# A change to a kernel

A Trainium2 kernel in Tile for eight cores. Each change is traced through the code before it is run; then its result is given, and at the end why.

## The inputs

From the reference program:

~~~python
D_MODEL = 1024
BATCH = 1
SEQ = 1024
DEPTH = 1
HEAD_DIM = 64
A_GROUPS = 12
A_WIDTH = A_GROUPS * HEAD_DIM
A_CHUNK = 128
B_BLOCKS = 12
B_WIDTH = 768
B_BLOCK_DIM = B_WIDTH // B_BLOCKS
B_CONV = 4
RG_C = 8.0
C_HEADS = 12
C_WIDTH = C_HEADS * HEAD_DIM
C_CONFIGS = ((128, 1), (512, 4), (2048, 16))
ATT_BLOCK = 128
N_BUCKETS = 32
MAX_DISTANCE = 2048
N_BRANCH = 3
D_FF = 2816
FFN_CONV = 3
EPS = 1e-6
NEG_INF = -1e30
IN_COLS = 2 * A_WIDTH + 2 * B_WIDTH + 3 * C_WIDTH + N_BRANCH * D_MODEL
kernel_name = "hybrid_gated_parallel_mixers"
_first_inputs = setup_float32
~~~

The reference program's inputs, by name, type and shape, before any split over the cores:

~~~text
x: bfloat16 [1, 1024, 1024]
c: bfloat16 [1, 1024]
w_ada: bfloat16 [1, 1024, 6144]
b_ada: bfloat16 [1, 6144]
norm1: bfloat16 [1, 1024]
w_in: bfloat16 [1, 1024, 8448]
a_ln: bfloat16 [1, 768]
a_ws: bfloat16 [1, 12, 128, 128]
a_bs: bfloat16 [1, 12, 128]
b_conv_w: bfloat16 [1, 4, 768]
b_conv_b: bfloat16 [1, 768]
b_wa: bfloat16 [1, 12, 64, 64]
b_ba: bfloat16 [1, 768]
b_wx: bfloat16 [1, 12, 64, 64]
b_bx: bfloat16 [1, 768]
b_lam: bfloat16 [1, 768]
rel_table: bfloat16 [32, 12]
p_a: bfloat16 [1, 768, 1024]
p_b: bfloat16 [1, 768, 1024]
p_c: bfloat16 [1, 768, 1024]
w_out: bfloat16 [1, 1024, 1024]
norm2: bfloat16 [1, 1024]
f_wgate: bfloat16 [1, 1024, 2816]
f_wup: bfloat16 [1, 1024, 2816]
f_conv_w: bfloat16 [1, 3, 2816]
f_conv_b: bfloat16 [1, 2816]
f_wdown: bfloat16 [1, 2816, 1024]
final_norm: bfloat16 [1024]
~~~

## The kernel

This version passes the check below. Parts that the changes do not touch are left out, as marked.

~~~python
import math
import numpy as np
import ml_dtypes
import concourse.bass as bass
from concourse import mybir
BF = mybir.dt.bfloat16
F32 = mybir.dt.float32
AF = mybir.ActivationFunctionType
OP = mybir.AluOpType
C8 = ("core_a", "core_b", "hbm")
GROUPS = [list(range(8))]
EPS = 1e-6
U_LEN = 1152
def input_shard_spec():
    return {
        "x": (None, C8, None),
        "f_wgate": (None, None, C8),
        "f_wup": (None, None, C8),
        "f_conv_w": (None, None, C8),
        "f_conv_b": (None, C8),
    }
def _bucket(dist):
    max_exact = 16
    d = np.maximum(dist, 1).astype(np.float32)
    large = max_exact + (np.log(d / max_exact) / np.log(2048 / max_exact) * 16).astype(np.int32)
    large = np.minimum(large, 31)
    return np.where(dist < max_exact, dist, large).astype(np.int32)
# ... lines 28 to 51 left out
def kernel(tc, ins, outs):
# ... lines 53 to 56 left out
    u_d = nc.dram_tensor("u_scratch", [2, U_LEN], F32)
# ... lines 58 to 62 left out
    sy = nc.sync
    def after(dma, on):
        tc.add_manual_dep(dma.ins, on.ins.name, mybir.DependencyInfo(mybir.DependencyClass.Sync, mybir.DependencyReason.DATA), reason="hold back")
        return dma
    def bcast(dst, src, name, **pat):
        with tc.collective(replica_groups=GROUPS, shared_outs=[dst], sems=1, stream=name) as cc:
            (recv,) = cc.sems
            n = cc.remote_dma_broadcast_einops(dst, src, remote_sem=recv, **pat)
            cc.wait_inc(recv, n, acquire=[dst])
            return cc.last_trigger
    def a2a(dst, src, name):
        pat = "R p S f -> S p R f" if len(dst.shape) == 3 else "R p S b f -> S p R b f"
        return bcast(dst, src, name, rearrange=pat)
    def ag(dst, src, name):
        pat = "R p f -> S p R f" if len(dst.shape) == 3 else "R p b f -> S p R b f"
        return bcast(dst, src, name, repeat=pat)
    with tc.sbuf_pool(name="pers", bufs=1) as pers, \
# ... lines 80 to 83 left out
        def mm_tile(shape=(128, 512), dt=F32):
            return psm.tile(list(shape), dt, name="mm", tag="mm")
        def big_tile(shape, dt=F32):
            return pss.tile(list(shape), dt, name="sps", tag="s")
        tcount = [0]
        def t_tile(shape, dt=F32, i=None):
            if i is None:
                tcount[0] += 1
                i = tcount[0] % 2
            return pst.tile(list(shape), dt, name="tps", tag=f"t{i}")
        xo = pers.tile([128, 1024], BF, name="xo")
        sy.dma_start(xo[:], x[0, :, :])
        pidS = nc.sync.partition_id()
        con = pers.tile([128, 512], BF, name="con")
        nc.scalar.dma_start(con[:], main_d[:, :])
        nc.scalar.preload_act_table_set("natural_log_exp_and_others")
        cT = pers.tile([128, 8], BF, name="cT")
        nc.scalar.dma_start(cT[:], ins["c"][:, :].rearrange("o (p j) -> p (o j)", j=8))
        ident, tri, ones, flip = (con[:, i * 128:(i + 1) * 128] for i in range(4))
        vra = pers.tile([32, 128], BF, name="vra")
        vr = pers.tile([32, 128], BF, name="vr")
# ... lines 105 to 109 left out
        def head_col(base, slot):
            return (hpS * 128 + base + spare * (7424 + 128 * slot - base) + last_core * 384) % 8321
        bs = pers.tile([12, 128], BF, name="bs")
        vr2 = pers.tile([4, 384], BF, name="vr2")
        nc.vector.memset(vr2[:], 0.0)
        ind = pers.tile([12, 768], BF, name="ind")
# ... lines 116 to 119 left out
        mhalf = pers.tile([128, 8], F32, name="mhalf")
        nc.vector.memset(mhalf[:], -0.5)
        epsc = pers.tile([128, 1], F32, name="epsc")
        nc.vector.memset(epsc[:], EPS)
        vca = pers.tile([128, 32], F32, name="vca")
        vc = pers.tile([128, 32], F32, name="vc")
        vf = pers.tile([128, 3, 4], F32, name="vf")
        adaL = pers.tile([128, 6], F32, name="adaL")
        ada1 = pers.tile([128, 8, 2], F32, name="ada1")
        ada2 = pers.tile([128, 8, 4], F32, name="ada2")
# ... lines 130 to 132 left out
        s1 = pers.tile([128, 8], F32, name="s1")
        s2 = pers.tile([128, 8], F32, name="s2")
        g1h = pers.tile([128, 8], F32, name="g1h")
        sp4 = pers.tile([128, 2], F32, name="sp4")
        hb = pers.tile([128, 2], F32, name="hb")
        xTo = pers.tile([128, 8, 128], F32, name="xTo")
        wsT = pers.tile([128, 12, 128], BF, name="wsT")
        BB = pers.tile([128, 2, 1024], F32, name="BB", tag="BB")
        relx = pers.tile([36, 2], BF, name="relx")
        wab = pers.tile([128, 2, 64], BF, name="wab")
        aln = pers.tile([128, 768], BF, name="aln")
        qn = pers.tile([128, 1024], BF, name="qn", tag="QZ")
        wpf = pers.tile([128, 3 * 6 * 1024], BF, name="wpf")
        wp = wpf[:].rearrange("p (b k n) -> p b k n", b=3, k=6)
        wo = pers.tile([128, 8, 1024], BF, name="wo", tag="WO")
        wg = pers.tile([128, 8, 384], BF, name="wg")
        wu = pers.tile([128, 8, 352], BF, name="wu")
        bdst = pers.tile([128, 8, 128], BF, name="bdst")
        cdst = pers.tile([128, 8, 128], BF, name="cdst")
        tr = pers.tile([128, 2, 1024], F32, name="tr", tag="TM")
        vln = pers.tile([128, 768], BF, name="vln")
        oa = pers.tile([128, 768], BF, name="oa")
        oT = pers.tile([128, 2, 6, 128], BF, name="oT")
        st6 = pers.tile([128, 2, 6], F32, name="st6")
        mv = pers.tile([128, 2], F32, name="mv")
        ra = pers.tile([128, 1], F32, name="ra")
        x0 = pers.tile([128, 1], F32, name="x0")
        nc.vector.memset(relx[:], 1.0)
        with tc.sbuf_pool(name="ph1", bufs=1) as ph1:
            xnT = ph1.tile([128, 8, 1024], BF, name="xnT")
            wB = [ph1.tile([128, 8, 128], BF, name=f"wB{j}", tag=f"wB{j}") for j in range(4)]
            wT = ph1.tile([128, 8, 320], BF, name="wT")
            wG = ph1.tile([128, 8, 256], BF, name="wG")
            wsn = ph1.tile([128, 12, 128], BF, name="wsn")
            cond = ph1.tile([128, 8], BF, name="cond")
            with tc.sbuf_pool(name="ph0", bufs=1) as ph0:
                wada = ph0.tile([128, 8, 256], BF, name="wada")
                sy.dma_start(wada[:], w_ada[:, :, bass.ds(pidS * 256, 256)])
                xA = [ph0.tile([128, 8, 4, 128], BF, name=f"xA{i}") for i in range(2)]
                def load_b(j):
                    base = 1536 + 768 * j
                    return sy.dma_start(wB[j][:], w_in[:, :, bass.ds(hpS * 128 + base if j == 1 else head_col(base, {2: 0, 3: 1, 0: 2}[j]), 128)])
# ... lines 175 to 177 left out
                side = pers.tile([36, U_LEN], BF, name="side", tag="AD")
# ... lines 179 to 187 left out
                junk = ph0.tile([128, 1024], BF, name="junk")
                ssq = ph0.tile([128, 4], F32, name="ssq")
# ... lines 190 to 193 left out
                th = ph0.tile([128, 8], F32, name="th")
                nc.vector.tensor_scalar(th[:], cT[:], -80.0, None, op0=OP.max)
                nc.scalar.activation(th[:], th[:], AF.Exp, scale=-1.0)
                dg = ph0.tile([128, 128], BF, name="dg")
# ... lines 198 to 201 left out
                xT = ph0.tile([128, 8, 128], BF, name="xT")
                trig = []
                def spin(n):
                    dps = big_tile((128, 512))
                    for i in range(n):
                        nc.tensor.matmul(dps[:], lhsT=ident, rhs=xo[:, 0:512], start=True, stop=True)
# ... lines 208 to 232 left out
                us = pers.tile([2, U_LEN], F32, name="us", tag="GD")
# ... lines 234 to 254 left out
                def wpart(b, hf):
                    nm = ("p_a", "p_b", "p_c")[b]
                    return lambda: sy.dma_start(wp[:, b, 3 * hf:3 * hf + 3], ins[nm][0].rearrange("(k p) n -> p k n", p=128)[:, 3 * hf:3 * hf + 3])
                def wopart(hf):
                    return lambda: sy.dma_start(wo[:, 4 * hf:4 * hf + 4], ins["w_out"][0].rearrange("(k p) n -> p k n", p=128)[:, 4 * hf:4 * hf + 4])
                wada2 = []
                def load_ada2():
                    for j in range(4):
                        wada2.append(ph1.tile([128, 2, 512], BF, name=f"wadb{j}", tag=f"wB{j}"))
                        d = sy.dma_start(wada2[j][:], w_ada[:, 2 * j:2 * j + 2, bass.ds(pidS * 512 + 2048, 512)])
                    return d
# ... lines 266 to 275 left out
                def more(inst, n=1):
                    for _ in range(n):
                        if loads:
                            after(loads.pop(0)(), inst)
                def modulate(k):
                    src = xA[k // 4][:, :, k % 4, :]
                    dst = xnT[:, k, :].rearrange("p (r t) -> p r t", t=128)
                    if k % 4 == 2:
                        nc.scalar.activation(dst, src, AF.Identity, bias=SH1[:, k:k + 1], scale=s1[:, k:k + 1])
                    else:
                        nc.vector.tensor_scalar(dst, src, s1[:, k:k + 1], SH1[:, k:k + 1], op0=OP.mult, op1=OP.add)
                mx = ph1
                def proj(w, n):
                    ps = mm_tile()
                    for k in range(8):
                        nc.tensor.matmul(ps[:], lhsT=w[:, k, :], rhs=xnT[:, k, n * 512:(n + 1) * 512], start=k == 0, stop=k == 7)
                    return ps
                xp = mx.tile([128, 3 + 1024], BF, name="xp")
# ... lines 294 to 310 left out
                lm = ph0.tile([128, 4], F32, name="lm")
# ... lines 312 to 320 left out
            with tc.sbuf_pool(name="mix", bufs=1, reuse_waits="tile") as mx:
                xb = mx.tile([128, 1040], BF, name="xb", tag="xb")[:, 0:1024]
                c1 = mx.tile([128, 1024], F32, name="c1", tag="c1")
                av = mx.tile([128, 1024], F32, name="av", tag="av")
                c2, xi = tr[:, 0, :], tr[:, 1, :]
                kT = mx.tile([128, 1024], BF, name="kT")
                gb = mx.tile([128, 1024], BF, name="gb")
                asrc = mx.tile([128, 8, 192], BF, name="asrc")
                vv = mx.tile([128, 8, 130], BF, name="vv")
                bsrc = mx.tile([128, 8, 128], BF, name="bsrc")
                csrc = mx.tile([128, 8, 128], BF, name="csrc")
                gsrc = mx.tile([128, 8, 2, 128], BF, name="gsrc")
# ... lines 333 to 363 left out
                def gate(b, n, chunk):
                    ps = mm_tile()
                    for k in range(8):
                        nc.tensor.matmul(ps[:], lhsT=wG[:, k, b * 128:(b + 1) * 128], rhs=xnT[:, k, n * 512:(n + 1) * 512], start=k == 0, stop=k == 7)
                        if chunk and k % 2 == 1 and k < 7:
                            yield .53
                    i_ = (nc.scalar.activation(gsrc[:, 4 * n:4 * n + 4, b, :], ps[:].rearrange("p (s t) -> p s t", t=128), AF.Tanh, scale=0.5))
                    if b + n == 0:
                        more(i_)
                    yield .53
                nc.scalar.activation(c1[:], c1[:], AF.Sqrt)
                nc.scalar.preload_act_table_set("gelu_apprx_tanh_and_others")
                adst = pers.tile([128, 8, 192], BF, name="adst", tag="AD")
                gdst = pers.tile([128, 8, 2, 128], BF, name="gdst", tag="GD")
# ... lines 378 to 391 left out
                rqk = mx.tile([128, 2, 8, 128], BF, name="rqk", tag="av")
                rx = mx.tile([128, 8, 128], BF, name="rx", tag="c1")
                rv = mx.tile([128, 8, 130], BF, name="rv", tag="xb")
# ... lines 395 to 398 left out
                SP_, PB, PT, ST, OPS = {}, {}, {}, {}, {}
                at = tc.sbuf_pool(name="att", bufs=2)
                with at as at:
                    def S(grp):
                        for h in range(2):
                            SP_[h] = big_tile((128, 1024))
                        for q, qb in enumerate(grp):
                            for n in range(0, (qb + 1) * 128, 512):
                                e = min(n + 512, (qb + 1) * 128)
                                for h in range(2):
                                    r_ = slice(64 * h, 64 * h + 64)
                                    nc.tensor.matmul(SP_[h][:, 512 * q + n:512 * q + e], lhsT=qn[r_, qb * 128:(qb + 1) * 128], rhs=kT[r_, n:e], start=True, stop=True)
                    SBT = {}
                    def TT(grp, h):
                        if h == 0:
                            ST[grp] = at.tile([128, 2, 4], F32, name="st")
                        sb = SBT[h] = at.tile([128, 1024], F32, name="sb")
                        for q, qb in enumerate(grp):
                            c = slice(512 * q, 512 * q + (qb + 1) * 128)
                            nc.vector.tensor_tensor_reduce(sb[:, c], SP_[h][:, c], BB[:, h, 896 - qb * 128:1024], 1.0, 3e38, OP.add, OP.min, ST[grp][:, q, h:h + 1])
                    def E(grp, h):
                        pb = PB[h] = at.tile([128, 1024], BF, name=f"pb{h}", bufs=1)
                        for q, qb in enumerate(grp):
                            c = slice(512 * q, 512 * q + (qb + 1) * 128)
                            nc.scalar.activation(pb[:, c], SBT[h][:, c], AF.Exp, bias=ST[grp][:, q, h:h + 1], scale=-1.0)
                    def T(grp, h):
# ... lines 425 to 431 left out
                        pt = PT[h] = at.tile([128, 1024], BF, name=f"pt{h}", bufs=1)
                        w = i * 128
                        if h == 0:
                            more(nc.scalar.activation(pt[:, 0:w], tps[:, 0:w], AF.Copy), 2 if grp == order[0] else 1)
                        elif grp == (4,):
                            nc.scalar.activation(pt[:, 0:w], tps[:, 0:w], AF.Copy)
                        else:
                            nc.vector.tensor_copy(pt[:, 0:w], tps[:, 0:w])
                    def PV(grp):
                        nq = len(grp)
                        ops = t_tile((128, nq, 130), F32, 0)
                        for h in range(2):
                            i = 0
                            for q, qb in enumerate(grp):
                                for kb in range(qb + 1):
                                    nc.tensor.matmul(ops[:, q, 65 * h:65 * h + 65], lhsT=PT[h][:, i * 128:(i + 1) * 128], rhs=vv[:, kb, 65 * h:65 * h + 65], start=kb == 0, stop=kb == qb)
                                    i += 1
                        nc.vector.reciprocal(ST[grp][:, 0:nq, 2:4], ops[:, :, 0:130:129])
                        for q, qb in enumerate(grp):
                            nc.vector.tensor_tensor(csrc[:, qb, :].rearrange("p (h e) -> p h e", h=2), ops[:, q, 1:129].rearrange("p (h e) -> p h e", h=2),
                                                    ST[grp][:, q, 2:4].unsqueeze(2).broadcast_to([128, 2, 64]), op=OP.mult)
                    tm2 = []
                    sh2 = pers.tile([128, 8, 2], BF, name="sh2")
                    sh2f = pers.tile([128, 8], F32, name="sh2f")
                    bgu = pers.tile([128, 3, 2], F32, name="bgu")
                    gbias = pers.tile([128, 3], F32, name="gbias")
                    wsum = pers.tile([128, 3], F32, name="wsum")
                    fd = pers.tile([128, 8, 128], BF, name="fd")
                    def filler():
# ... lines 461 to 476 left out
                        for b, n in ((1, 1),):
                            for i, cost in enumerate(gate(b, n, True)):
                                next(steps, None)
                                yield cost
# ... lines 481 to 483 left out
                        for q in range(2):
                            ps = mm_tile((128, 768), BF)
                            for i in range(6):
                                nc.tensor.transpose(ps[:, i * 128:(i + 1) * 128], wsn[:, q * 6 + i, :], ident)
                            nc.scalar.activation(wsT[:, q * 6:q * 6 + 6, :], ps[:].rearrange("p (g t) -> p g t", t=128), AF.Copy)
                            yield .4
                        aps2 = mm_tile((128, 8))
                        for s in range(4):
                            for j in range(8):
                                nc.tensor.matmul(aps2[:, s:s + 1], lhsT=wada2[j // 2][:, j % 2, s * 128:(s + 1) * 128], rhs=cond[:, j:j + 1], start=j == 0, stop=j == 7)
                        nc.vector.tensor_tensor(adaL[:, 2:6], aps2[:, 0:4], vc[:, 18:22], op=OP.add)
                        ag(ada2[:], adaL[:, 2:6], "ada2")
                        yield .8
                        def mixer(i):
                            ps = mm_tile((128, 384))
                            nc.tensor.matmul(ps[:], lhsT=bs[:], rhs=ind[:, i * 384:(i + 1) * 384], start=True, stop=False)
                            for gg in range(6):
                                gi = i * 6 + gg
                                nc.tensor.matmul(ps[:, gg * 64:(gg + 1) * 64], lhsT=wsT[:, gi, :], rhs=vln[:, gi * 64:(gi + 1) * 64], start=False, stop=gg == 5)
                            nc.vector.tensor_tensor(oa[:, i * 384:(i + 1) * 384].rearrange("p (r c) -> p r c", c=96), ps[:].rearrange("p (r c) -> p r c", c=96), adst[:, 4 * i:4 * i + 4, 0:96], op=OP.mult)
                        mgt = pers.tile([128, 2, 8, 128], F32, name="mgt", tag="TM")
                        mixer(0)
                        yield .5
                        for b in (1, 0):
                            src = oT[:, 0] if b == 0 else bdst[:]
                            for c in range(4):
                                sl = slice(2 * c, 2 * c + 2)
                                ps = mm_tile((128, 2, 128))
                                for m in range(2):
                                    for k in range(6):
# ... lines 514 to 517 left out
                                yield .8
                                if b == 1 and c == 2:
                                    nc.vector.tensor_copy(sh2[:, :, 0], SH2)
                                    nc.vector.tensor_tensor(sh2f[:], SH2, sh2[:, :, 0], op=OP.subtract)
                                    nc.vector.tensor_copy(sh2[:, :, 1], sh2f[:])
                                    nc.vector.tensor_scalar(g1h[:], G1, 0.5, None, op0=OP.mult)
                                    nc.vector.scalar_tensor_tensor(s2[:], SC2, 1.0, vc[:, 8:16], op0=OP.add, op1=OP.mult)
                                    nc.vector.tensor_tensor(wsum[:], vf[:, :, 0], vf[:, :, 1], op=OP.add)
                                    nc.vector.tensor_tensor(wsum[:], wsum[:], vf[:, :, 2], op=OP.add)
                                    g.tensor_tensor(fd[:], ident.unsqueeze(1).broadcast_to([128, 8, 128]), vc[:, 0:8].unsqueeze(2).broadcast_to([128, 8, 128]), op=OP.mult)
                                if b == 0 and c == 1:
                                    gC = pers.tile([128, 8, 128], BF, name="gC", tag="AD")
                                    tm2.extend((gC, mgt))
                                    gv = gC[:].rearrange("p (r s) t -> p r s t", r=2)
                                    ps = t_tile((128, 2, 128), BF, 1)
                                    for r in range(2):
                                        nc.tensor.transpose(ps[:, r, :], rv[:, 6 + r, 1:129], ident)
                                    for slot, src_, sc in ((3, ps[:], 0.5), (0, rqk[:, 0, 6:8, ::-1], -4.0), (1, rqk[:, 1, 6:8, :], 0.5), (2, rx[:, 6:8, :], 0.5)):
                                        nc.scalar.activation(gv[:, :, slot, :], src_, AF.Tanh, scale=sc)
                                    yield .3
                                if b == 1 and c == 0:
                                    mixer(1)
                                    yield .5
                                if b == 1 and c == 1:
                                    to_channels(0, lambda j: oa[:, j * 128:(j + 1) * 128], ident)
                                    yield .4
                    def to_channels(i, src, perm):
                        ps = mm_tile((128, 768), BF)
                        for j in range(6):
                            nc.tensor.transpose(ps[:, j * 128:(j + 1) * 128], src(j), perm)
                        dst = oT[:, i].rearrange("p k t -> p (k t)")
                        if i == 0:
                            nc.vector.tensor_copy(dst, ps[:])
                        else:
                            nc.vector.tensor_copy(dst[:, 0:384], ps[:, 0:384])
                            nc.scalar.activation(dst[:, 384:768], ps[:, 384:768], AF.Copy)
                        return oT[:, i]
                    fl = filler()
                    credit = [0.0]
                    def fill(us):
                        credit[0] += us
                        while credit[0] > 0:
                            c = next(fl, None)
                            if c is None:
                                return
                            credit[0] -= c
                    order = [(7,), (6,), (5,), (4,), (3, 0), (2, 1)]
                    for t in range(8):
                        if t == 6:
                            S(order[0])
                            TT(order[0], 0)
                            TT(order[0], 1)
                        ps = (t_tile if t in (1, 2) else mm_tile)((128, 320))
                        for k in range(8):
                            nc.tensor.matmul(ps[:], lhsT=xnT[:, k, t * 128:(t + 1) * 128], rhs=wT[:, k, :], start=k == 0, stop=k == 7)
                        i_ = nc.scalar.activation(asrc[:, t, :], ps[:, 0:192], AF.Gelu_apprx_tanh)
                        nc.scalar.activation(vv[:, t, 1:129], ps[:, 192:320], AF.Copy)
                        if t == 3:
                            more(i_)
# ... lines 577 to 582 left out
                    quota = [2.3, 2.2, 2.1, 2.0, 1.8, 1.4]
                    for i, qb in enumerate(order):
                        nx = order[i + 1] if i + 1 < len(order) else None
                        if nx is not None:
                            S(nx)
# ... lines 588 to 600 left out
                        PV(qb)
                    trc = a2a(cdst[:], csrc[:], "C")
                    bps = big_tile((128, 3, 2, 2))
                    nc.vector.memset(bps[:], 0.0)
                    fill(99)
                    gC, mgt = tm2
                    while loads:
                        more(last)
        with tc.sbuf_pool(name="ph2", bufs=1, reuse_waits="tile") as p2:
            mg = mgt[:, 0]
            tm = mgt[:, 1]
            mgb = p2.tile([128, 8, 128], BF, name="mgb")
            g.tensor_copy(wg[:, :, 352:384], wu[:, :, 320:352])
            def shift_part(ts):
                for t in ts:
                    pw = (128, 128, 96)[t]
                    for wi, wt in enumerate((wg, wu)):
                        for k in range(8):
                            nc.tensor.matmul(bps[0:pw, t, wi, :], lhsT=wt[:, k, t * 128:t * 128 + pw], rhs=sh2[:, k, :], start=k == 0, stop=k == 7)
            wd = p2.tile([128, 3, 8, 1024], BF, name="wd")
            wdr = ins["f_wdown"][0].rearrange("(r c) n -> c r n", r=8)
            def load_wd(t, on):
                pw = (128, 128, 96)[t]
                for q in range(2):
                    after(sy.dma_start(wd[0:pw, t, 4 * q:4 * q + 4], wdr[t * 128:t * 128 + pw, 4 * q:4 * q + 4]), on)
            load_wd(0, trc)
            shift_part((0,))
            src = oT[:, 1]
            for hf in range(2):
                ps = (t_tile if hf else mm_tile)((128, 384), BF)
                for j in range(3):
                    nc.tensor.transpose(ps[:, j * 128:(j + 1) * 128], cdst[:, 3 * hf + j, :], flip)
                dst = src[:, 3 * hf:3 * hf + 3].rearrange("p k t -> p (k t)")
                if hf == 0:
                    nc.vector.tensor_copy(dst, ps[:])
                else:
                    nc.scalar.activation(dst, ps[:], AF.Copy)
            shift_part((1,))
            def ctile(c):
                return (mm_tile if c % 2 == 0 else t_tile)((128, 2, 128))
            for c in range(4):
                ps = ctile(c)
                sl = slice(2 * c, 2 * c + 2)
                for m in range(2):
                    for k in range(6):
                        nc.tensor.matmul(ps[:, m, :], lhsT=wp[:, 2, k, (2 * c + m) * 128:(2 * c + m + 1) * 128], rhs=src[:, k, :], start=k == 0, stop=k == 5)
                nc.vector.scalar_tensor_tensor(tm[:, sl, :], gC[:, 2 * c:2 * c + 2, :], 1.0, ps[:], op0=OP.add, op1=OP.mult)
                nc.vector.tensor_tensor(mgb[:, sl, :], mg[:, sl, :], tm[:, sl, :], op=OP.add)
            x1T = pers.tile([128, 8, 128], F32, name="x1T", tag="BB")
            xn2 = wpf[:, 0:8192].rearrange("p (c r f) -> p c r f", c=4, r=8)
            r2b = p2.tile([128, 8, 128], F32, name="r2b")
            sq = p2.tile([128, 8, 128], BF, name="sq")
            ys = p2.tile([128, 8, 128], BF, name="ys")
            nc.scalar.preload_act_table_set("natural_log_exp_and_others")
            def wout(ps, c, m, ks):
                mm = 2 * c + m
                for k in ks:
                    nc.tensor.matmul(ps[:, m, :], lhsT=wo[:, k, mm * 128:(mm + 1) * 128], rhs=mgb[:, k, :], start=m == 0 and k == 0, stop=m == 1 and k == 7)
            for c in range(4):
                if c == 0:
                    wps = [ctile(0), ctile(1)]
                    for cc, m, ks in ((0, 0, range(6)), (0, 1, range(6)), (1, 0, range(6)), (0, 0, (6, 7)), (0, 1, (6, 7)), (1, 0, (6, 7)), (1, 1, range(8))):
                        wout(wps[cc], cc, m, ks)
                elif c > 1:
                    wps.append(ctile(c))
                    for m in range(2):
                        wout(wps[c], c, m, range(8))
                ps = wps[c]
                for m in range(2):
                    mm = 2 * c + m
                    nc.vector.scalar_tensor_tensor(x1T[:, mm, :], ps[:, m, :], g1h[:, mm:mm + 1], xTo[:, mm, :], op0=OP.mult, op1=OP.add)
                    if m == 0:
                        nc.scalar.activation(ys[:, mm, :], x1T[:, mm, :], AF.Copy, scale=s2[:, mm:mm + 1])
                    else:
                        nc.vector.tensor_scalar(ys[:, mm, :], x1T[:, mm, :], s2[:, mm:mm + 1], None, op0=OP.mult)
                ag(xn2[:, c], ys[:, 2 * c:2 * c + 2, :].rearrange("p k t -> p (k t)"), f"Y{c}")
                nc.scalar.activation(sq[:, 2 * c:2 * c + 2, :], x1T[:, 2 * c:2 * c + 2, :], AF.Square)
            shift_part((2,))
            nc.vector.tensor_copy(bgu[:], bps[:, :, :, 0])
            nc.vector.tensor_tensor(bgu[:], bgu[:], bps[:, :, :, 1], op=OP.add)
            nc.vector.tensor_tensor(wsum[:], wsum[:], bgu[:, :, 0], op=OP.mult)
            nc.vector.tensor_tensor(gbias[:], wsum[:], vf[:, :, 3], op=OP.add)
            with tc.sbuf_pool(name="ffn", bufs=2) as fp:
                PW = (128, 128, 96)
                units = [(t, n) for t in (0, 2, 1) for n in range(2)]
                hdst, hsrc, gps = [], [], []
                for t in range(3):
                    hsrc.append(p2.tile([128, 8, 128], BF, name=f"hs{t}"))
                    hdst.append(p2.tile([128, 8, 128], BF, name=f"hd{t}"))
                    gps.append(fp.tile([128, 2 + 1024], BF, name=f"gp{t}", bufs=1))
                nc.gpsimd.memset(hsrc[2][96:128], 0.0)
                PS = []
                for i in range(6):
                    fn = (mm_tile, lambda: big_tile((128, 512)), lambda: t_tile((128, 512)))[i % 3]
                    PS.append([fn(), fn()] if i < 2 else None)
                def banks(i):
                    fn = (mm_tile, lambda: big_tile((128, 512)), lambda: t_tile((128, 512)))[i % 3]
                    if PS[i] is None:
                        PS[i] = [fn(), fn()]
                    return PS[i]
                def mms(i, wi, ks):
                    t, n = units[i]
                    pw = PW[t]
                    wt = (wg, wu)[wi]
                    for k in ks:
                        nc.tensor.matmul(banks(i)[wi][0:pw, :], lhsT=wt[:, k, t * 128:t * 128 + pw], rhs=xn2[:, k // 2, 4 * n:4 * n + 4, (k % 2) * 128:(k % 2) * 128 + 128], start=k == 0, stop=k == 7)
                def mms_last(i):
                    n = units[i][1]
                    for k in range(8):
                        nc.tensor.matmul(banks(i)[0][:], lhsT=wg[:, k, 256:384], rhs=xn2[:, k // 2, 4 * n:4 * n + 4, (k % 2) * 128:(k % 2) * 128 + 128], start=k == 0, stop=k == 7)
                def half(n):
                    return slice(64 * n, 64 * n + 64)
                def mms_pair(i, j):
                    for u in (i, j):
                        banks(u)
                    for k in range(8):
                        for u in (i, j):
                            n = units[u][1]
                            nc.tensor.matmul(banks(u)[1][half(n), :], lhsT=wu[:, k, 256:320], rhs=xn2[:, k // 2, 4 * n:4 * n + 4, (k % 2) * 128:(k % 2) * 128 + 128], start=k == 0, stop=k == 7)
                def up_part(i, b, rows, dst):
                    n = units[i][1]
                    nc.vector.tensor_tensor(UP[i][dst, :].rearrange("p (s t) -> p s t", t=128), banks(i)[b][rows, :].rearrange("p (s t) -> p s t", t=128), r2b[rows, 4 * n:4 * n + 4, :], op=OP.mult)
                def up_32(i):
                    UP[i] = fp.tile([128, 512], F32, name="up", bufs=3)
                    up_part(i, 0, slice(96, 128), slice(64, 96))
                def up_64(i):
                    up_part(i, 1, half(units[i][1]), slice(0, 64))
                def pview(i, wi):
                    return banks(i)[wi][0:PW[units[i][0]], :].rearrange("p (s t) -> p s t", t=128)
                CV, GE, UP = {}, {}, {}
                def head(i):
                    t, n = units[i]
                    pw, gp = PW[t], gps[t]
                    nc.vector.tensor_tensor(gp[0:pw, 2 + n * 512:2 + (n + 1) * 512].rearrange("p (s t) -> p s t", t=128), pview(i, 0), r2b[0:pw, 4 * n:4 * n + 4, :], op=OP.mult)
                    cv = CV[i] = fp.tile([128, 512], F32, name="cv")
                    if i == 5:
                        nc.vector.tensor_scalar(cv[0:pw, :], gp[0:pw, 2 + n * 512:514 + n * 512], vf[0:pw, t, 2:3], None, op0=OP.mult)
                    else:
                        nc.scalar.activation(cv[0:pw, :], gp[0:pw, 2 + n * 512:514 + n * 512], AF.Copy, scale=vf[0:pw, t, 2:3])
                    if 0 < i < 5:
                        c2 = fp.tile([128, 512], F32, name="c2", bufs=1)
                        nc.scalar.activation(c2[0:pw, :], gp[0:pw, 1 + n * 512:513 + n * 512], AF.Copy, scale=vf[0:pw, t, 1:2])
                        g.tensor_tensor(cv[0:pw, :], cv[0:pw, :], c2[0:pw, :], op=OP.add)
                def conv(i, with_up=True):
                    t, n = units[i]
                    pw, gp, cv = PW[t], gps[t], CV[i]
                    if not 0 < i < 5:
                        nc.vector.scalar_tensor_tensor(cv[0:pw, :], gp[0:pw, 1 + n * 512:513 + n * 512], vf[0:pw, t, 1:2], cv[0:pw, :], op0=OP.mult, op1=OP.add)
                    nc.vector.scalar_tensor_tensor(cv[0:pw, :], gp[0:pw, n * 512:512 + n * 512], vf[0:pw, t, 0:1], cv[0:pw, :], op0=OP.mult, op1=OP.add)
                    ge = GE[i] = fp.tile([128, 512], BF, name="ge")
                    nc.scalar.activation(ge[0:pw, :], cv[0:pw, :], AF.Gelu_apprx_tanh, bias=gbias[0:pw, t:t + 1])
                    if with_up:
                        up_(i)
                def up_(i):
                    t, n = units[i]
                    pw = PW[t]
                    up = UP[i] = fp.tile([128, 512], F32, name="up", bufs=3)
                    nc.vector.tensor_tensor(up[0:pw, :].rearrange("p (s t) -> p s t", t=128), pview(i, 1), r2b[0:pw, 4 * n:4 * n + 4, :], op=OP.mult)
                def tail(i):
                    t, n = units[i]
                    pw = PW[t]
                    if i == 5:
                        nc.vector.scalar_tensor_tensor(hsrc[t][0:pw, 4 * n:4 * n + 4, :].rearrange("p s t -> p (s t)"), UP[i][0:pw, :], bgu[0:pw, t, 1:2], GE[i][0:pw, :], op0=OP.add, op1=OP.mult)
                    else:
                        up = UP[i]
                        nc.scalar.activation(up[0:pw, :], up[0:pw, :], AF.Identity, bias=bgu[0:pw, t, 1:2])
                        g.tensor_tensor(hsrc[t][0:pw, 4 * n:4 * n + 4, :].rearrange("p s t -> p (s t)"), up[0:pw, :], GE[i][0:pw, :], op=OP.mult)
                    if n == 1:
                        a2a(hdst[t][:], hsrc[t][:], f"H{t}")
                for t in range(3):
                    nc.vector.tensor_scalar(gps[t][:, 0:2], bgu[:, t, 0:1].broadcast_to([128, 2]), -1.0, None, op0=OP.mult)
                for c in range(4):
                    for i in range(2):
                        for wi in range(2):
                            mms(i, wi, (2 * c, 2 * c + 1))
                    if c == 0:
                        ps = t_tile((128, 128))
                        for k in range(8):
                            nc.tensor.matmul(ps[:], lhsT=ones, rhs=sq[:, k, :], start=k == 0, stop=k == 7)
                        r2 = p2.tile([128, 128], F32, name="r2")
                        nc.scalar.activation(r2[:], ps[:], AF.Ln, bias=epsc[:], scale=1.0 / 1024)
                        nc.scalar.activation(r2[:], r2[:], AF.Exp, scale=-0.5)
                        trx = ag(r2b[:], r2[:], "r2")
                        nc.scalar.preload_act_table_set("gelu_apprx_tanh_and_others")
                        load_wd(2, trx)
                        load_wd(1, trx)
                head(0)
                head(1)
                conv(0)
                tail(0)
                mms_last(2)
                head(2)
                conv(1)
                tail(1)
                mms_last(3)
                head(3)
                conv(2, False)
                up_32(2)
                up_32(3)
                mms_pair(2, 3)
                conv(3, False)
                mms(4, 0, range(8))
                mms(4, 1, range(8))
                head(4)
                up_64(2)
# ... lines 806 to 808 left out
                up_(4)
                conv(4, False)
                tail(4)
                mms(5, 0, range(8))
                mms(5, 1, range(8))
                head(5)
                conv(5)
                tail(5)
                nc.scalar.preload_act_table_set("natural_log_exp_and_others")
                TK = [slice(0, 68), slice(68, 128)]
                W = [68, 60]
                fin = [pers.tile([68, 2, 8, 512], BF, name="fin0", tag="WO")[:]] + [wpf[0:60, 8192:16384].rearrange("p (h r f) -> p h r f", h=2, r=8)]
                X2, SQ, SPS, OPS2, YP = {}, {}, {}, {}, {}
                first, last_ = (0, 2, 5, 7), (1, 4, 6, 7)
                def bank(q, m):
                    b = (0, 0, 1, 1, 1, 2, 2, 3)[m]
                    return YP[q][b][:, m - first[b], :]
                def start(q, *fns):
                    YP[q] = [fn((128, 5, W[q])) for fn in fns]
                    X2[q] = fp.tile([128, 8, W[q]], BF, name="x2", tag="ge")
                    SQ[q] = fp.tile([128, 8, W[q]], BF, name="sq2", tag="up", bufs=3)
                    SPS[q] = YP[q][3][0:W[q], 4, 0:1]
                def down(q, ms, ts):
                    for m in ms:
                        for t in ts:
                            for r in range(8):
                                nc.tensor.matmul(bank(q, m)[:, 0:W[q]], lhsT=wd[0:PW[t], t, r, m * 128:(m + 1) * 128], rhs=hdst[t][0:PW[t], r, TK[q]],
                                                 start=t == 0 and r == 0 and m in first, stop=t == 1 and r == 7 and m in last_)
                def post(q, ms, sq_dve=False):
                    for m in ms:
                        nc.vector.scalar_tensor_tensor(X2[q][:, m, :], bank(q, m)[:, 0:W[q]], G2[:, m:m + 1], x1T[:, m, TK[q]], op0=OP.mult, op1=OP.add)
                    a = X2[q][:, ms[0]:ms[-1] + 1, :]
                    if sq_dve:
                        nc.vector.tensor_tensor(SQ[q][:, ms[0]:ms[-1] + 1, :], a, a, op=OP.mult)
                    else:
                        nc.scalar.activation(SQ[q][:, ms[0]:ms[-1] + 1, :], a, AF.Square)
                def turn(q, ms):
                    for m in ms:
                        nc.tensor.matmul(OPS2[q][m // 4][:, m % 4 * 128:m % 4 * 128 + 128], lhsT=X2[q][:, m, :], rhs=fd[:, m, :], start=True, stop=True)
                def sums(q, ms):
                    for m in ms:
                        nc.tensor.matmul(SPS[q], lhsT=SQ[q][:, m, :], rhs=ones[:, 0:1], start=m == 0, stop=m == 7)
                def close(q):
                    OPS2[q] = [t_tile((W[q], 512), F32, h) for h in range(2)]
                    turn(q, range(7))
                    sums(q, range(7))
# ... lines 855 to 857 left out
                    sf = p2.tile([w, 1], F32, name=f"sf{q}")
                    nc.scalar.activation(sf[:], SPS[q], AF.Ln, bias=epsc[0:w, :], scale=1.0 / 1024)
                    nc.scalar.activation(sf[:], sf[:], AF.Exp, scale=-0.5)
                    yo = fp.tile([w, 2, 512], BF, name="yo", tag="cv")
                    nc.scalar.activation(yo[:, 0, :], OPS2[q][0][:], AF.Copy, scale=sf[:])
                    nc.vector.tensor_scalar(yo[:, 1, :], OPS2[q][1][:], sf[:], None, op0=OP.mult)
                    dst = out[0].rearrange("(r p) (h d) -> h p r d", p=128, h=2)
                    for h in range(2):
                        ag(fin[q][:, h], yo[:, h], f"F{q}{h}")
                    for h in range(2):
                        sy.dma_start(out=dst[h, TK[q]], in_=fin[q][:, h])
                mm_ = mm_tile
                BANKS = (range(2), range(2, 5), range(5, 7), (7,))
                start(0, mm_, mm_, big_tile, big_tile)
                for ts in ((0,), (2,)):
                    down(0, range(8), ts)
                for ms in BANKS:
                    down(0, ms, (1,))
                    post(0, ms, ms == (7,))
                start(1, mm_, mm_, big_tile, big_tile)
                down(1, (0,), (0, 2, 1))
                close(0)
# ... lines 880 to 884 left out
~~~

## The check

Each version is built for the chip and then run in the instruction-level simulator with its race detector on. The run must end, and the outputs must be finite and agree with the reference within bounds. A version can fail by a data race, a semaphore race, a deadlock, NaN or inf, wrong values, a read of memory that it has not written, or a refusal by the build. The simulator fills memory that was never written with NaN and refuses most reads of bytes that still belong to an earlier tile. Tile gives a tile its slot at its first write; tiles of one tag take their slots in the order in which the code first writes them, while other ready work may be reordered; a deadlock over slots is found when the kernel is built. The race detector takes semaphore waits and drains, with what follows from them, as order. Queue order serves between TensorE's matmuls and transposes, except in the row-tile case below; on another engine it does not order a compute instruction's write after an earlier compute instruction's read, whatever the distance. It also counts as data races, when nothing orders them, two engines on one PSUM bank and 32-partition quadrant, reads included; two matmuls from different row tiles of one tiling mode into one bank and quadrant; and two Pool instructions in which different Q7 cores both read or both write the same 16 partitions, the cores being counted from each operand's start partition. A wait on an engine's compute instruction covers its earlier compute instructions. Most reads of SBUF or PSUM bytes last written under another tensor's name are refused, padding included.

## Change 1, to the kernel above

~~~diff
--- before.py
+++ after.py
@@ -619,11 +619,11 @@
                             nc.tensor.matmul(bps[0:pw, t, wi, :], lhsT=wt[:, k, t * 128:t * 128 + pw], rhs=sh2[:, k, :], start=k == 0, stop=k == 7)
             wd = p2.tile([128, 3, 8, 1024], BF, name="wd")
             wdr = ins["f_wdown"][0].rearrange("(r c) n -> c r n", r=8)
-            def load_wd(t, on):
+            def load_wd(t, on, parts=((0, 4), (4, 8))):
                 pw = (128, 128, 96)[t]
-                for q in range(2):
-                    after(sy.dma_start(wd[0:pw, t, 4 * q:4 * q + 4], wdr[t * 128:t * 128 + pw, 4 * q:4 * q + 4]), on)
-            load_wd(0, trc)
+                for a, b in parts:
+                    after(sy.dma_start(wd[0:pw, t, a:b], wdr[t * 128:t * 128 + pw, a:b]), on)
+            load_wd(0, trc, ((0, 4), (4, 6)))
             shift_part((0,))
             src = oT[:, 1]
             for hf in range(2):
@@ -647,39 +647,42 @@
                 nc.vector.scalar_tensor_tensor(tm[:, sl, :], gC[:, 2 * c:2 * c + 2, :], 1.0, ps[:], op0=OP.add, op1=OP.mult)
                 nc.vector.tensor_tensor(mgb[:, sl, :], mg[:, sl, :], tm[:, sl, :], op=OP.add)
             x1T = pers.tile([128, 8, 128], F32, name="x1T", tag="BB")
-            xn2 = wpf[:, 0:8192].rearrange("p (c r f) -> p c r f", c=4, r=8)
+            PIECES = ((0,), (1, 2), (3, 4), (5, 6, 7))
+            def piece(p):
+                a = 1024 * p[0]
+                return wpf[:, a:a + 1024 * len(p)].rearrange("p (r f) -> p r f", r=8)
+            def xk(k, n):
+                p = [p for p in PIECES if k in p][0]
+                return piece(p)[:, 4 * n:4 * n + 4, (k - p[0]) * 128:(k - p[0] + 1) * 128]
             r2b = p2.tile([128, 8, 128], F32, name="r2b")
             sq = p2.tile([128, 8, 128], BF, name="sq")
             ys = p2.tile([128, 8, 128], BF, name="ys")
             nc.scalar.preload_act_table_set("natural_log_exp_and_others")
-            def wout(ps, c, m, ks):
-                mm = 2 * c + m
+            def wout(ps, m, ks, one=False):
                 for k in ks:
-                    nc.tensor.matmul(ps[:, m, :], lhsT=wo[:, k, mm * 128:(mm + 1) * 128], rhs=mgb[:, k, :], start=m == 0 and k == 0, stop=m == 1 and k == 7)
-            for c in range(4):
-                if c == 0:
-                    wps = [ctile(0), ctile(1)]
-                    for cc, m, ks in ((0, 0, range(6)), (0, 1, range(6)), (1, 0, range(6)), (0, 0, (6, 7)), (0, 1, (6, 7)), (1, 0, (6, 7)), (1, 1, range(8))):
-                        wout(wps[cc], cc, m, ks)
-                elif c > 1:
-                    wps.append(ctile(c))
-                    for m in range(2):
-                        wout(wps[c], c, m, range(8))
-                ps = wps[c]
-                for m in range(2):
-                    mm = 2 * c + m
-                    nc.vector.scalar_tensor_tensor(x1T[:, mm, :], ps[:, m, :], g1h[:, mm:mm + 1], xTo[:, mm, :], op0=OP.mult, op1=OP.add)
-                    if m == 0:
-                        nc.scalar.activation(ys[:, mm, :], x1T[:, mm, :], AF.Copy, scale=s2[:, mm:mm + 1])
-                    else:
-                        nc.vector.tensor_scalar(ys[:, mm, :], x1T[:, mm, :], s2[:, mm:mm + 1], None, op0=OP.mult)
-                ag(xn2[:, c], ys[:, 2 * c:2 * c + 2, :].rearrange("p k t -> p (k t)"), f"Y{c}")
-                nc.scalar.activation(sq[:, 2 * c:2 * c + 2, :], x1T[:, 2 * c:2 * c + 2, :], AF.Square)
-            shift_part((2,))
-            nc.vector.tensor_copy(bgu[:], bps[:, :, :, 0])
-            nc.vector.tensor_tensor(bgu[:], bgu[:], bps[:, :, :, 1], op=OP.add)
-            nc.vector.tensor_tensor(wsum[:], wsum[:], bgu[:, :, 0], op=OP.mult)
-            nc.vector.tensor_tensor(gbias[:], wsum[:], vf[:, :, 3], op=OP.add)
+                    nc.tensor.matmul(ps, lhsT=wo[:, k, m * 128:(m + 1) * 128], rhs=mgb[:, k, :], start=(one or m % 2 == 0) and k == 0, stop=(one or m % 2 == 1) and k == 7)
+            w0, w1, w2 = mm_tile((128, 128)), mm_tile((128, 128)), ctile(1)
+            wps = [w0[:], w1[:], w2[:, 0, :], w2[:, 1, :]]
+            for ks in (range(6), (6, 7)):
+                for m in range(3):
+                    wout(wps[m], m, ks, m < 2)
+            wout(wps[3], 3, range(8))
+            for m in range(8):
+                if m in (4, 6):
+                    w = ctile(m // 2)
+                    wps += [w[:, 0, :], w[:, 1, :]]
+                    for mm in (m, m + 1):
+                        wout(wps[mm], mm, range(8))
+                nc.vector.scalar_tensor_tensor(x1T[:, m, :], wps[m], g1h[:, m:m + 1], xTo[:, m, :], op0=OP.mult, op1=OP.add)
+                if m % 2 == 0 and m:
+                    nc.scalar.activation(ys[:, m, :], x1T[:, m, :], AF.Copy, scale=s2[:, m:m + 1])
+                else:
+                    nc.vector.tensor_scalar(ys[:, m, :], x1T[:, m, :], s2[:, m:m + 1], None, op0=OP.mult)
+                for i, p in enumerate(PIECES):
+                    if p[-1] == m:
+                        ag(piece(p), ys[:, p[0]:m + 1, :].rearrange("p k t -> p (k t)"), f"Y{i}")
+                if m % 2 == 1:
+                    nc.scalar.activation(sq[:, m - 1:m + 1, :], x1T[:, m - 1:m + 1, :], AF.Square)
             with tc.sbuf_pool(name="ffn", bufs=2) as fp:
                 PW = (128, 128, 96)
                 units = [(t, n) for t in (0, 2, 1) for n in range(2)]
@@ -689,10 +692,7 @@
                     hdst.append(p2.tile([128, 8, 128], BF, name=f"hd{t}"))
                     gps.append(fp.tile([128, 2 + 1024], BF, name=f"gp{t}", bufs=1))
                 nc.gpsimd.memset(hsrc[2][96:128], 0.0)
-                PS = []
-                for i in range(6):
-                    fn = (mm_tile, lambda: big_tile((128, 512)), lambda: t_tile((128, 512)))[i % 3]
-                    PS.append([fn(), fn()] if i < 2 else None)
+                PS = [None] * 6
                 def banks(i):
                     fn = (mm_tile, lambda: big_tile((128, 512)), lambda: t_tile((128, 512)))[i % 3]
                     if PS[i] is None:
@@ -703,11 +703,11 @@
                     pw = PW[t]
                     wt = (wg, wu)[wi]
                     for k in ks:
-                        nc.tensor.matmul(banks(i)[wi][0:pw, :], lhsT=wt[:, k, t * 128:t * 128 + pw], rhs=xn2[:, k // 2, 4 * n:4 * n + 4, (k % 2) * 128:(k % 2) * 128 + 128], start=k == 0, stop=k == 7)
+                        nc.tensor.matmul(banks(i)[wi][0:pw, :], lhsT=wt[:, k, t * 128:t * 128 + pw], rhs=xk(k, n), start=k == 0, stop=k == 7)
                 def mms_last(i):
                     n = units[i][1]
                     for k in range(8):
-                        nc.tensor.matmul(banks(i)[0][:], lhsT=wg[:, k, 256:384], rhs=xn2[:, k // 2, 4 * n:4 * n + 4, (k % 2) * 128:(k % 2) * 128 + 128], start=k == 0, stop=k == 7)
+                        nc.tensor.matmul(banks(i)[0][:], lhsT=wg[:, k, 256:384], rhs=xk(k, n), start=k == 0, stop=k == 7)
                 def half(n):
                     return slice(64 * n, 64 * n + 64)
                 def mms_pair(i, j):
@@ -716,7 +716,7 @@
                     for k in range(8):
                         for u in (i, j):
                             n = units[u][1]
-                            nc.tensor.matmul(banks(u)[1][half(n), :], lhsT=wu[:, k, 256:320], rhs=xn2[:, k // 2, 4 * n:4 * n + 4, (k % 2) * 128:(k % 2) * 128 + 128], start=k == 0, stop=k == 7)
+                            nc.tensor.matmul(banks(u)[1][half(n), :], lhsT=wu[:, k, 256:320], rhs=xk(k, n), start=k == 0, stop=k == 7)
                 def up_part(i, b, rows, dst):
                     n = units[i][1]
                     nc.vector.tensor_tensor(UP[i][dst, :].rearrange("p (s t) -> p s t", t=128), banks(i)[b][rows, :].rearrange("p (s t) -> p s t", t=128), r2b[rows, 4 * n:4 * n + 4, :], op=OP.mult)
@@ -767,12 +767,18 @@
                         g.tensor_tensor(hsrc[t][0:pw, 4 * n:4 * n + 4, :].rearrange("p s t -> p (s t)"), up[0:pw, :], GE[i][0:pw, :], op=OP.mult)
                     if n == 1:
                         a2a(hdst[t][:], hsrc[t][:], f"H{t}")
-                for t in range(3):
-                    nc.vector.tensor_scalar(gps[t][:, 0:2], bgu[:, t, 0:1].broadcast_to([128, 2]), -1.0, None, op0=OP.mult)
                 for c in range(4):
                     for i in range(2):
                         for wi in range(2):
-                            mms(i, wi, (2 * c, 2 * c + 1))
+                            mms(i, wi, PIECES[c])
+                        if c == 0 and i == 0:
+                            shift_part((2,))
+                            nc.vector.tensor_copy(bgu[:], bps[:, :, :, 0])
+                            nc.vector.tensor_tensor(bgu[:], bgu[:], bps[:, :, :, 1], op=OP.add)
+                            nc.vector.tensor_tensor(wsum[:], wsum[:], bgu[:, :, 0], op=OP.mult)
+                            nc.vector.tensor_tensor(gbias[:], wsum[:], vf[:, :, 3], op=OP.add)
+                            for t in range(3):
+                                nc.vector.tensor_scalar(gps[t][:, 0:2], bgu[:, t, 0:1].broadcast_to([128, 2]), -1.0, None, op0=OP.mult)
                     if c == 0:
                         ps = t_tile((128, 128))
                         for k in range(8):
@@ -782,6 +788,7 @@
                         nc.scalar.activation(r2[:], r2[:], AF.Exp, scale=-0.5)
                         trx = ag(r2b[:], r2[:], "r2")
                         nc.scalar.preload_act_table_set("gelu_apprx_tanh_and_others")
+                        load_wd(0, trx, ((6, 8),))
                         load_wd(2, trx)
                         load_wd(1, trx)
                 head(0)
~~~

### Trace

1. The hunks in order.
- `load_wd` takes a `parts` list. The early call loads parts (0,4) and (4,6) of `wd[:, 0]`.
- `xn2` is replaced by `piece(p)` and `xk(k, n)` over `wpf[:, 0:8192]`, cut 1, 2, 2, 3.
- The `wout` loop is rewritten: two separate `mm` tiles, then `ctile(1)`, `ctile(2)`, `ctile(3)`, with `start`/`stop` depending on `one` and on m's parity. `ys` for m=0 moves to VectorE, and the gathers fire at m = 0, 2, 4, 7.
- `shift_part((2,))`, the `bgu`/`gbias` arithmetic and the `gps` edge writes move into the FFN loop, after unit 0's first piece.
- `PS` becomes fully lazy, and the three matmul helpers read through `xk`.
- `load_wd(0, trx, ((6, 8),))` is added before `load_wd(2, trx)`.

2. Is every byte of `wd[:, 0]` written before `down(0, range(8), ts)` with t=0 reads r = 0..7? The early call writes r 0:4 and 4:6, and the late call writes 6:8. The source slice `wdr[t * 128:t * 128 + pw, a:b]` uses the same a:b. t=1 and t=2 use the default, which is the old split. The union is 0:8 with no overlap. The late part hangs on `trx`, the r2 gather's trigger, defined on the line above; `load_wd(2, trx)` already hangs there. The r2 gather needs `sq` and nothing from `wd`, so no cycle arises.

3. Do the pieces tile the region? The starts are 1024·p[0] = 0, 1024, 3072, 5120; the lengths are 1024, 2048, 2048, 3072; the ends are 1024, 3072, 5120, 8192. There is no gap or overlap, and `fin`'s second part starts at 8192. Views are [128, 8, 128], [128, 8, 256], [128, 8, 256] and [128, 8, 384], each with three dimensions, so `ag` picks `R p f -> S p R f`. The sources `ys[:, p[0]:m + 1, :]` are 128, 256, 256 and 384 wide and match.

4. Does `xk` pick the right columns? k=0: piece 0, columns 0:128. k=2: piece (1,2), offset (2−1)·128 = 128:256. k=7: piece (5,6,7), 256:384. The sender put `ys[:, k]` at exactly that offset. n picks ranks 4n..4n+3, so the operand is [128, 4, 128], 512 columns as before, paired with weight row block k. All readers of the old `xn2` (`mms`, `mms_last`, `mms_pair`) are converted, and no printed line keeps the name.

5. Can a remote piece land on `wp` data still being read? `wp[:, 0]` is 0:6144 and `wp[:, 1]` is 6144:12288; `wp[:, 2]` starts at 12288. The pieces cover the first and part of the second, whose readers are the filler's merges, issued before `fill(99)` ends. Each gather declares its destination in `shared_outs=[dst]`, a view of the same tile `wpf`, so the earlier local readers are attached to those bytes. Piece 3 spans 5120:8192 and therefore both branches; the declaration covers the whole span.

6. Output projection accumulation. w0: m=0, k 0..5 then 6, 7, with `one` true: start at k=0, stop at k=7. w1 likewise, in its own tile, hence its own bank. w2: m=2 starts at k=0 and clears the bank's bits; m=3 runs only after m=2's k=6, 7, with no start. The Trainium skill's PSUM page says a matmul without `first_mm` overwrites where the bit is clear, and m=3's columns 128:256 were not written since the clear. So m=3, k=0 overwrites and the rest add. Stop comes at m=3, k=7, before any read of w2. For m=4..7, the even one starts and the odd one rides along, both complete before the reads. Values are right.

7. Indexing of `wps`: length 4 before the loop, 6 after m=4, 8 after m=6. `wps[m]` exists on every trip. The loop visits m=0: `scalar_tensor_tensor` from w0, `tensor_scalar` to `ys[:, 0]`, gather Y0. m=2 and m=4: ScalarE copy, then Y1 and Y2. m=7: VectorE, then Y3 over 5..7, whose members were all written. `sq` is filled in pairs at m = 1, 3, 5, 7, so all eight blocks exist before the `ones` matmul.

8. Slots of `mm`, whose count sits in an omitted line; take the tightest plausible two. The writes go C-merge c=0 (A), c=2 (B), w0 (A), w1 (B), `ctile(2)` (A, after m=0's read), unit 0's two banks (B after m=1's read, A after the reads for m=4, 5). Each release is a VectorE read that needs only PE work issued earlier. For t tags there are still two tiles here, `ctile(1)` and `ctile(3)`, so the parity of `tcount` is unchanged. The sum-of-squares tile takes the tag of `ctile(1)`, whose readers at m=2, 3 precede it.

9. Slots of `s`. `bps` holds one from the attention phase. Previously its last readers came before unit 1's first write. Do they still? In trip c=0, i=0 runs `mms(0, 0, (0,))` and `mms(0, 1, (0,))`, then `shift_part((2,))`, then the `bgu` copy and add that read `bps`; only afterwards does i=1 write the two `big_tile((128, 512))`. With two slots, the second waits for the VectorE reads, which depend on the shift matmuls already queued. The early creation for i < 2 is gone, but a slot is taken at first write, so dropping it changes nothing.

10. Does PE stall for ever with the shift matmuls behind `mms(0, 0, (0,))`, which needs Y0 from all cores? Y0 needs `ys[:, 0]` on each core, from w0, `g1h`, `xTo` and `s2`; none comes from `bgu` or `bps`. The other gathers are also issued from work ahead of that point. No cycle.

11. Are moved values ready for their readers? `gps[t][:, 0:2]` is first read by `head(1)` or `conv(0)`; `gbias` by `conv(0)`; `bgu` by `tail(0)`. All come after the c loop. The shift for t=2 uses 96 columns, 256:352 of `wg` and `wu`, both in range. Partitions 96:128 of `bps` at t=2 hold the earlier memset zero, so the full-height copy reads written data. Its starts clear bits only in its own bank, while unit 0's open groups are in `mm` banks.

12. PSUM sharing by engine: VectorE reads w0 while PE writes w1 or w2, in different tiles and so different banks. VectorE reads w2 only after m=3's last matmul, since both halves are issued ahead of the read. Each VectorE instruction takes one PSUM input. The ScalarE and VectorE writers of `ys` touch different blocks.

13. Open-ended names: `p`, `i`, `w` and `m` are rebound in the kernel's scope. The printed functions take `w` and `m` as parameters, loop variables or locals of their own, and `piece` has its own `p`. Part of `close` is left out (its `w`), so nothing is guessed there.

14. Weighing: the riskiest new access is the uneven remote piece in `wpf` read through `xk`, closed by the offsets 0, 1024, 3072, 5120 agreeing with `ys[:, p[0]:m + 1, :]`. The next is `bps` giving up its slot, closed by the `bgu` reads standing before i=1. No fault was found, so the forecast is that this version runs to the end with correct values.

Verdict before the run: it passes the check (chance of passing: 86 in 100).

### Result

The version passed the check.

## Why change 1 passed

A near version deadlocked:

~~~text
concourse.bass_interp.DeadlockException: Deadlock detected!
Tile sps_1427 (needed by I-1431, InstMatmult from kernel.py::709) is waiting for a slot of tag 's' of pool 'ps_s' (bufs=2); all of that tag's slots are held by sps_1129, sps_1426.
If the tiles on a line above must be live at the same time, raise bufs= for their tag or give some of them another tag.
Core 0, ins I-1432, InstMatmult from kernel.py::619 deadlocked waiting for instruction I-1431, InstMatmult from kernel.py::709 to start in instruction I-1432
Core 0, ins I-1433, InstMatmult from kernel.py::619 deadlocked waiting for instruction I-1432, InstMatmult from kernel.py::619 to start in instruction I-1433
[cut]
~~~

From that version to this one:

~~~diff
--- before.py
+++ after.py
@@ -693,8 +693,5 @@
                     gps.append(fp.tile([128, 2 + 1024], BF, name=f"gp{t}", bufs=1))
                 nc.gpsimd.memset(hsrc[2][96:128], 0.0)
-                PS = []
-                for i in range(6):
-                    fn = (mm_tile, lambda: big_tile((128, 512)), lambda: t_tile((128, 512)))[i % 3]
-                    PS.append([fn(), fn()] if i < 2 else None)
+                PS = [None] * 6
                 def banks(i):
                     fn = (mm_tile, lambda: big_tile((128, 512)), lambda: t_tile((128, 512)))[i % 3]
@@ -775,12 +772,13 @@
                         for wi in range(2):
                             mms(i, wi, PIECES[c])
+                        if c == 0 and i == 0:
+                            shift_part((2,))
+                            nc.vector.tensor_copy(bgu[:], bps[:, :, :, 0])
+                            nc.vector.tensor_tensor(bgu[:], bgu[:], bps[:, :, :, 1], op=OP.add)
+                            nc.vector.tensor_tensor(wsum[:], wsum[:], bgu[:, :, 0], op=OP.mult)
+                            nc.vector.tensor_tensor(gbias[:], wsum[:], vf[:, :, 3], op=OP.add)
+                            for t in range(3):
+                                nc.vector.tensor_scalar(gps[t][:, 0:2], bgu[:, t, 0:1].broadcast_to([128, 2]), -1.0, None, op0=OP.mult)
                     if c == 0:
-                        shift_part((2,))
-                        nc.vector.tensor_copy(bgu[:], bps[:, :, :, 0])
-                        nc.vector.tensor_tensor(bgu[:], bgu[:], bps[:, :, :, 1], op=OP.add)
-                        nc.vector.tensor_tensor(wsum[:], wsum[:], bgu[:, :, 0], op=OP.mult)
-                        nc.vector.tensor_tensor(gbias[:], wsum[:], vf[:, :, 3], op=OP.add)
-                        for t in range(3):
-                            nc.vector.tensor_scalar(gps[t][:, 0:2], bgu[:, t, 0:1].broadcast_to([128, 2]), -1.0, None, op0=OP.mult)
                         ps = t_tile((128, 128))
                         for k in range(8):
~~~

The tightest place is tag `s` of pool `ps_s`, which has `bufs=2`. `bps = big_tile((128, 3, 2, 2))` holds one slot from the attention phase until its last read. Unit 1 takes two more through `banks(i)`, one for `wi` 0 and one for `wi` 1.

In the near version `shift_part((2,))` and the `bgu` reads of `bps` stood after the whole `i` loop of trip c=0. Unit 1's second bank was therefore first written before the last matmuls and reads of `bps`. The message shows this: `sps_1427` waits while `sps_1129` and `sps_1426` hold both slots, and the `shift_part` matmul I-1432 waits for I-1431 to start. `sps_1129` is `bps`, which was written in the attention phase and whose last accesses are still to come, so it must hold a slot; the other two, numbered consecutively, are unit 1's banks. In this kernel `tc.manual_schedule` holds TensorE's matmuls in written order (the message has I-1432 waiting for I-1431 to start), so the matmul that needs the slot blocks the matmuls that would lead to its release.

Here `if c == 0 and i == 0:` puts the last shift matmuls and both reads of `bps` ahead of unit 1's first write. The second slot then waits only on VectorE reads whose matmuls are already queued. The `PS = [None] * 6` edit is not what cures it, since a slot is taken at first write (rule of the check, settled by Tile's slot behaviour). A build-time deadlock gives no program.

On a chip. No chip run of this version is shown, and a pass in the simulator leaves that open.

The trace in hindsight. The forecast was right. Step 9 decided it: it found `bps` in one of the slots, the `bgu` reads before the i=1 writes, and that early creation changes nothing. Step 10 closed the PE side.

Step 8 rested on a guess about left-out pool lines ("take the tightest plausible two"); the message prints 2 only for tag `s`. Its "The sum-of-squares tile takes the tag of `ctile(1)`" holds on recount: the t tiles go `ctile(1)`, `ctile(3)`, then that tile, and two tags alternate, so the first and third share a tag.

One detail of step 2 is false: `trx` is not defined on the line above `load_wd(0, trx, ((6, 8),))` but two lines above, with the table preload between; nothing rests on it. Step 11 is loose in "`head(1)` or `conv(0)`": `head(1)` reads no column of `gps[0]` below 513, so the first reader of the edge columns is `conv(0)`, which is still after the c loop. The pass settles the doubt over `mm` slots and the `wpf` overlap in steps 5 and 8 for the simulator.

To carry over. When work is moved around a tile that holds one of a tag's few PSUM slots, and TensorE's matmuls are held in written order as here, check that its last matmuls and reads are issued before the first write of the tile that needs that slot, since that order can turn a late release into a deadlock.
